# A change to a kernel

A Trainium2 kernel in raw Bass. Each change is traced through the code before it is run; then its result is given, and at the end why.

## The inputs

From the reference program:

~~~python
D_MODEL = 1024
BATCH = 1
SEQ = 512
DEPTH = 2
GRID_W = 64
CTX_LEN = 256
Q_BLOCK = 128
ROPE_BASE = 10000.0
EPS = 1e-6
NEG_INF = -1e30
MLA_HEADS = 8
MLA_Q_RANK = 256
MLA_KV_RANK = 128
MLA_NOPE = 64
MLA_ROPE = 32
MLA_V = 64
SWA_HEADS = 8
SWA_KV_HEADS = 2
SWA_DIM = 64
SWA_WINDOW = 128
NA_HEADS = 8
NA_DIM = 64
NA_KH = 8
NA_KW = 16
GQA_HEADS = 4
GQA_KV_HEADS = 2
GQA_DIM = 128
D_FF = 2816
CONV_W = 3
EVEN_MLA_IN = MLA_Q_RANK + MLA_KV_RANK + MLA_ROPE
EVEN_SWA_IN = (SWA_HEADS + 2 * SWA_KV_HEADS) * SWA_DIM
EVEN_IN = EVEN_MLA_IN + EVEN_SWA_IN
EVEN_MIX = MLA_HEADS * MLA_V + SWA_HEADS * SWA_DIM
ODD_NA_IN = 3 * NA_HEADS * NA_DIM
ODD_GQA_IN = (GQA_HEADS + 2 * GQA_KV_HEADS) * GQA_DIM
ODD_IN = ODD_NA_IN + ODD_GQA_IN
ODD_MIX = NA_HEADS * NA_DIM + GQA_HEADS * GQA_DIM
kernel_name = 'hybrid_mla_swa_natten_gqa_convffn_prefix'
~~~

The reference program's inputs, by name, type and shape:

~~~text
x: float32 [1, 512, 1024]
c: float32 [1, 1024]
ctx: float32 [1, 256, 1024]
c_ctx: float32 [1024]
ada_w: float32 [2, 1024, 6144]
ada_b: float32 [2, 6144]
pre_mix_g: float32 [2, 1024]
post_mix_g: float32 [2, 1024]
pre_ffn_g: float32 [2, 1024]
post_ffn_g: float32 [2, 1024]
ffn_up: float32 [2, 1024, 5632]
ffn_conv_w: float32 [2, 3, 2816]
ffn_conv_b: float32 [2, 2816]
ffn_down: float32 [2, 2816, 1024]
even_w_in: float32 [1, 1024, 1184]
even_w_out: float32 [1, 1024, 1024]
mla_q_norm_g: float32 [1, 256]
mla_w_uq: float32 [1, 256, 768]
mla_kv_norm_g: float32 [1, 128]
mla_w_ukv: float32 [1, 128, 1024]
swa_sink: float32 [1, 8]
odd_w_in: float32 [1, 1024, 2560]
odd_w_out: float32 [1, 1024, 1024]
na_rpb: float32 [1, 8, 15, 31]
gqa_q_g: float32 [1, 128]
gqa_k_g: float32 [1, 128]
~~~

## The kernel

This version passes the check below. Parts that the changes do not touch are left out, as marked.

~~~python
import math
from collections import namedtuple
from contextlib import ExitStack
import concourse.bass as bass
import numpy as np
from concourse import mybir
P = 128
D = 1024
LAT, CTX = 512, 256
ROWS = LAT + CTX
LT, NT = LAT // P, ROWS // P
KC = D // P
GRID_W = 64
EPS = 1e-6
NEG = -1e30
# ... lines 16 to 18 left out
EVEN_IN, ODD_IN = 1184, 2560
FF = 2816
FT = FF // P
ADA_COLS = 256
ADA_UNITS = 6 * D // ADA_COLS
ADA_FIRST = 2 * D // ADA_COLS
ADA_USES = (ADA_UNITS - ADA_FIRST) // 2
WIDE = 512
WIDES = 2 * D // WIDE
TZ_W = 2 * GRID_W - 1
GROUPS, GROUP = 4, 32
# ... lines 30 to 37 stand in the diff
        self.eng, self.sem, self.n, self.term = eng, sem, 0, 0
    def inc(self, instruction):
        instruction.then_inc(self.sem, 1)
        self.n += 1
    def wait(self):
        self.eng.wait_ge(self.sem, self.term + self.n)
def run_loop(eng, first, last, body, chain=None, growth=0):
# ... lines 45 to 49 left out
    with eng.Fori(first, last) as i:
# ... lines 51 to 54 left out
        if chain is not None:
            assert chain.n - start == growth, (chain.n - start, growth)
            chain.term, chain.n = 0, start + growth * (last - first)
class Attention:
    def __init__(self, name, heads, d, dv, tiles, mix_chunk, pairs, behind=None):
# ... lines 60 to 63 left out
        self.acols = ROWS if self.full else LAT
        self.units = [self.unit(t) for t in ([0, 4, 1, 5, 2, 3] if self.full else range(LT))]
# ... lines 66 to 68 left out
        self.preps = {"mla": [("q", halves), ("k", halves), ("x", halves)], "swa": [("q", halves), ("k", halves)],
                      "na": [("q", lat), ("k", halves)], "gqa": [("q", lat), ("k", halves), ("x", lat)]}[name]
        self.prep_at = [1, 2, 3] if self.full else [0, 1, 2]
        n = len(self.preps)
        self.first = int(name == "mla")
        follows = {"mla": 2, "na": 3}.get(name, 0)
# ... lines 75 to 82 left out
        for k, (p, u) in enumerate(self.steps):
            for x in range(2):
                self.unit_round[k, x] = r
                r += 1
            if p + 1 < pairs and u in self.prep_at[:n]:
                self.prep_round[p + 1, self.prep_at.index(u)] = r
                r += 1
            elif p + 1 == pairs and u in self.prep_at[:follows]:
                self.next_round[self.prep_at.index(u)] = r
# ... lines 92 to 103 stand in the diff
        return t, (lo, min(t + 2, LT) - lo), (LT, NT - LT)
    def prep_end(self, p):
        return self.prep_round[p, len(self.preps) - 1] + 1
    def first_step(self, p):
        return p * self.nu
def run_of(first, second):
    return [(st, k) for st in (first, second) for k in range(len(st.a.steps))]
def next_pair(st, second, p):
    if p + 1 < st.a.pairs:
        return st, p + 1
    return (second, 0) if st is not second else (None, 0)
PEStage = namedtuple("PEStage", "a begin scores probs_t pv prep prep_in")
ActStage = namedtuple("ActStage", "a begin exp probs outputs prep")
# ... lines 117 to 122 stand in the diff
    ALU, ACT, AX = mybir.AluOpType, mybir.ActivationFunctionType, mybir.AxisListType
    ds = bass.ds
    def scratch(name, shape):
        return nc.dram_tensor(name, shape, fp32)
    proj = [scratch("proj_even", [ROWS, EVEN_IN]), scratch("proj_odd", [ROWS, ODD_IN])]
    mla_q = scratch("mla_q", [ROWS, 8 * MLA_D])
    mla_kv = scratch("mla_kv", [ROWS, 8 * 2 * NOPE])
    xs = [scratch(f"x_after_{n}", [ROWS, D]) for n in ("mix0", "ffn0", "mix1")]
    mods = scratch("mods", [2, 2, 6 * D])
    toeplitz = scratch("toeplitz", [8 * 15, GRID_W * TZ_W])
    ctx = ExitStack()
    with ctx:
# ... lines 135 to 138 left out
        G_EL, Y_EL = FT * ROWS, NT * D
        arena_at = (nc.sbuf_base + 31) // 32 * 32
        arena = sb("arena", [P, G_EL + Y_EL])
        act_at = arena_at + 4 * (G_EL + Y_EL)
        act_hi, act_lo = sb("act_hi", [P, KC, ROWS], f32r), sb("act_lo", [P, KC, ROWS], f32r)
# ... lines 144 to 146 left out
        rope = {w: sb(f"rope{w}", [P, LT, 2, w]) for w in (16, 32, 64)}
        band = sb("band", [P, 9 * P])
        colmask = sb("colmask", [P, 3, WIN])
# ... lines 150 to 168 left out
        G = arena[:, 0:G_EL].rearrange("p (t r) -> p t r", t=FT)
        Y = arena[:, G_EL:G_EL + Y_EL].rearrange("p (t d) -> p t d", t=NT)
        conv_acc = arena[:, G_EL:G_EL + 2 * ROWS].rearrange("p (s r) -> p s r", s=2)
        ada_raw = arena[:, G_EL + 2 * ROWS:G_EL + 2 * ROWS + 4096].rearrange("p (s k c) -> p s k c", s=2, k=KC)
        ada_sum = arena[:, G_EL + Y_EL - 2 * ADA_COLS:].rearrange("p (v c) -> p v c", v=2)
        def kilo(n):
            return arena[:, n * D:(n + 1) * D]
# ... lines 176 to 179 left out
        wide_row = arena[:, 8 * D:10 * D]
        wide_raw = [arena[:, 14 * D + n * KC * WIDE:14 * D + (n + 1) * KC * WIDE].rearrange("p (k c) -> p k c", k=KC)
                    for n in range(2)]
        wide_raw += [nc.alloc_sbuf_tensor_at(f"wide_raw{n}", [P, KC, WIDE], fp32, offset=act_at + n * 4 * KC * ROWS)
                     for n in range(2)]
        sel = sb("sel", [P, 2, P])
        at = [arena_at]
        def split(name, shape):
            n = math.prod(shape[1:])
            t = nc.alloc_sbuf_tensor_at(name, shape, f32r, offset=at[0])
            at[0] += 4 * n
            return t
        c_at = at[0]
        at_end = c_at + 4 * 16 * ROWS
        lat_t = [split(f"latent_{x}", [P, 3, ROWS]) for x in ("hi", "lo")]
        at[0] = at_end
        cur = [(at_end - arena_at) // 4]
        def plain(n):
            v = arena[:, cur[0]:cur[0] + n]
            cur[0] += n
            assert cur[0] <= G_EL + Y_EL
            return v
        cur[0] = (c_at - arena_at) // 4
# ... lines 203 to 213 stand in the diff
        v_raw = [plain(NT * P) for _ in range(2)]
        assert cur[0] <= G_EL
        cur[0] = G_EL + 2 * 512
        bias_at = cur[0]
# ... lines 218 to 225 stand in the diff
        sunk = [[plain(ROWS + 2) for _ in range(2)] for _ in range(2)]
        cur[0] = plain_at - 2 * D
        stage = [plain(512) for _ in range(4)] + [arena[:, 8704 + i * 512:9216 + i * 512] for i in range(3)]
        early_raw = [ada_raw[:, 0], ada_raw[:, 1], arena[:, 4608:4608 + 2048].rearrange("p (k c) -> p k c", k=KC)]
        scrap = arena[:, 6912:6912 + 2 * 512]
        mla_in = [plain(MLA_IN) for _ in range(NT)]
        cur[0] = G_EL
        tmp = [plain(512) for _ in range(2)]
        assert cur[0] <= bias_at
# ... lines 235 to 261 left out
        head_in = [sem("head_in0"), sem("head_in1")]
        v_in = [sem("v_in0"), sem("v_in1")]
# ... lines 264 to 266 left out
        base_in, bias_ready = sem("base_in"), sem("bias_ready")
# ... lines 268 to 276 left out
        MLA = Attention("mla", 8, MLA_D, 64, NT, 0, 4)
        SWA = Attention("swa", 8, 64, 64, NT, 4, 4, MLA)
        NA = Attention("na", 8, 64, 64, LT, 0, 4)
        GQA = Attention("gqa", 4, 128, 128, LT, 4, 2, NA)
        ATT = [[MLA, SWA], [NA, GQA]]
        head_fills, v_fills = {"mla": 0}, {"mla": 0}
        for prev, a in ((MLA, SWA), (SWA, NA), (NA, GQA)):
            head_fills[a.name] = head_fills[prev.name] + prev.pairs // 2 * prev.load_inc
            v_fills[a.name] = v_fills[prev.name] + prev.pairs // 2 * prev.v_inc
        IN_CHUNKS = [[(0, MLA_IN, range(NT)), (MLA_IN, 512, range(NT)), (MLA_IN + 512, 256, range(NT))],
                     [(0, 512, range(LT)), (512, 512, range(NT)), (1024, 512, range(NT)),
                      (1536, 512, range(LT)), (2048, 512, range(NT))]]
        ROWT = [NT, LT]
        CVEC = [(cvec[:, :, :], C["streams"])]
        FIRST = [(ident[:, :], C["ident"]), (sel[:, :, :], C["sel"])]
        CONSTS = [(band[:, :], C["band"]), (colmask[:, :, :], C["colmask"])]
        CONSTS += [(rope[w][:, :, :, :], C[f"rope{w}"]) for w in rope]
        CONSTS += [(conv[:, :, :, :], C["conv"])]
        CONSTS += [(g_mla[:, 0:Q_RANK], I["mla_q_norm_g"].to_broadcast([P, Q_RANK])),
                   (g_mla[:, Q_RANK:], I["mla_kv_norm_g"].to_broadcast([P, KV_RANK])),
                   (g_gqa[:, 0, :], I["gqa_q_g"].to_broadcast([P, P])),
                   (g_gqa[:, 1, :], I["gqa_k_g"].to_broadcast([P, P])),
                   (sinks[:, :], I["swa_sink"].to_broadcast([P, 8]))]
# ... lines 300 to 307 left out
        PHASES = [
            ("ada", dict(t=WIDES)),
            ("norm0", dict(norm_growth(NT, 0, 1, 2), mod=0)),
            ("in0", dict(t=22, th=NT, mm=2 * accs[0] + 4 * NT, w=8, ev=accs[0] + 4 * NT,
                         st=accs[0] - NT + 4 * NT, nsq=NT)),
            ("mla", att_growth(MLA)), ("swa", att_growth(SWA)),
            ("out0", dict(mm=4 * N0, w=4, ev=2 * N0)),
            ("norm1", norm_growth(N0, 1, 1, 2)),
            ("up0", dict(t=ADA_UNITS, mm=2 * FT, w=FT, f=FT)),
            ("down0", dict(mm=FT * N0, w=FT, ev=2 * N0, g=FT)),
            ("norm2", norm_growth(NT, 1, 1, 2)),
            ("in1", dict(mm=2 * accs[1], w=10, ev=accs[1], st=accs[1], nsq=LT + NT)),
            ("na", att_growth(NA)), ("gqa", att_growth(GQA)),
            ("out1", dict(mm=4 * N1, w=4, ev=2 * N1)),
            ("norm3", norm_growth(N1, 1, 1, 1)),
            ("up1", dict(mm=2 * FT, w=FT, f=FT)),
            ("down1", dict(mm=2 * FT // 2 * N1, w=FT, ev=2 * N1, g=FT)),
            ("norm4", norm_growth(N1, 1, 0, 1)),
        ]
        BASE, total = {}, dict.fromkeys("t th mm w ev st s tt pv hd y h xl xs mod gain nm nsq f g".split(), 0)
# ... lines 328 to 345 left out
        def on_vector(layer, c, t):
            spec = IN_SPECS[layer][c]
            return bool(spec["norms"]) or (spec["rope"] is not None and t < LT)
# ... lines 349 to 355 left out
        def in_done(layer, c, x):
            n = sum(2 * len(in_tiles(layer, b)) if b < len(IN_CHUNKS[layer]) else NT for b in range(c))
            return base(f"in{layer}", "mm") + n + (len(in_tiles(layer, c)) if c < len(IN_CHUNKS[layer]) else 0) + x + 1
# ... lines 359 to 365 left out
        def turned_home(a, what, s, tiles):
            dst = {"q": qt, "k": kt, "x": xt}[what][s]
            if a.name == "na" and what == "q":
                by_column = dst[:, 0:LAT].rearrange("p (t r c) -> p r t c", t=LT, c=HALO)
                return by_column[:, 2 * tiles[0]:2 * tiles[-1] + 2]
            return dst[:, tiles[0] * P:(tiles[-1] + 1) * P]
        def turned_bank(a, what, b, n):
            if a.name == "na" and what == "q":
                return bank(b, n * P).rearrange("p (r t c) -> p r t c", t=LT, c=HALO)
# ... lines 375 to 381 left out
        def at_least(eng, sem, value):
            if not (isinstance(value, int) and value <= 0):
                eng.wait_ge(sem, value)
# ... lines 385 to 414 left out
        def last_mm(name, t):
            T = NORM_TILES[name]
            order = late_order(T) if "down" in AFTER[name] else out_order(T)
            return base(name, "mm") - len(order) + ends(order, t)
        def first_slot_free(name):
            T = NORM_TILES[name]
            order = late_order(T) if "down" in AFTER[name] else out_order(T)
            return base(name, "mm") - len(order) + max(i for i, (_, n) in enumerate(order) if n % 2 == 0) + 1
        def loads_less(u):
            return 32 * (u >= base("in1", "w"))
        TURNS_OUT = {NT: (6, 7, 9), LT: (5, 6)}
# ... lines 426 to 432 left out
        def x_source(name, t):
            k = NORMS[name][5]
            if k is None:
                return I["x"][0, t * P:(t + 1) * P, :] if t < LT else I["ctx"][0, (t - LT) * P:(t - LT + 1) * P, :]
# ... lines 437 to 440 left out
        def _(sp):
            def raw_free(u):
                at_least(sp, w_lo_done, u - 1)
            def k_unit(u, w, k0, kn, c0, cn):
# ... lines 445 to 447 left out
                if kn == 1:
                    for a, b in ((0, cn // 2), (cn // 2, cn)):
                        sp.dma_start(dst[:, 0, a:b], v[:, k0, c0 + a:c0 + b]).then_inc(w_in[u % 2], 16)
                else:
                    for a, b in ((0, kn // 2), (kn // 2, kn)):
                        sp.dma_start(dst[:, a:b, :], v[:, k0 + a:k0 + b, c0:c0 + cn]).then_inc(w_in[u % 2], 16)
# ... lines 454 to 458 left out
            def down_unit(layer, k, half, slot, at=0):
                for j in range(2):
                    src = I["ffn_down"][layer][ds((k + j) * P, P), half * 512:(half + 1) * 512]
                    sp.dma_start(w_raw[:, slot, at + j * 512:at + (j + 1) * 512], src)\
                        .then_inc((w_in_late if at else w_in)[slot], 16)
            def ada_unit(layer, g, slot):
# ... lines 465 to 467 left out
                sp.dma_start(late_bias[0:33:32, slot], b.to_broadcast([2, ADA_COLS])).then_inc(ada_in[slot], 16)
            def early_unit(i):
# ... lines 470 to 475 left out
                sp.dma_start(late_bias[0:2, slot], b.to_broadcast([2, ADA_COLS])).then_inc(early_in[slot], 16)
            def mod_loads(name):
# ... lines 478 to 481 left out
                for m, lc in enumerate((gate, scale, shift)):
                    if lc is None:
                        continue
                    for v in range(NORM_STREAMS[name]):
                        src = mods[lc[0], v:v + 1, lc[1] * D:(lc[1] + 1) * D]
                        sp.dma_start(mod_row[m][v], src.to_broadcast([P, D])).then_inc(mod_in, 16)
            def gain_loads(name):
                post, pre = NORMS[name][3:5]
                for n, g in enumerate((post, pre)):
                    if g is not None:
                        src = I[g[0]][g[1]:g[1] + 1, :]
                        src = src.to_broadcast([P, D]).rearrange("p (a c) -> p a c", a=2)
                        sp.dma_start(gain_home(name, n), src).then_inc(gain_in, 16)
            def x_moves(name, tiles):
                T, st = NORM_TILES[name], NORMS[name][6]
                for t in tiles:
# ... lines 498 to 501 left out
                        sp.wait_ge(h_scaled, base(name, "h") + t - 1)
                    elif t >= 2:
                        sp.wait_ge(x_added, base(name, "y") + t - 1)
                        q = t - 2
                        dst = out[0, q * P:(q + 1) * P, :] if st == "out" else xs[st][q * P:(q + 1) * P, :]
                        sp.dma_start(dst, x_new[q % 2]).then_inc(x_st[q % 2], 16)
# ... lines 508 to 521 stand in the diff
                def load_v(p, s):
                    v = v_raw[s].rearrange("p (t c) -> p t c", t=NT)
                    if a.name == "mla":
                        for x in range(2):
                            sp.dma_start(v[:, :, x * 64:(x + 1) * 64],
                                         rows(mla_kv, (2 * p + x) * 2 * NOPE + NOPE, NOPE)).then_inc(v_in[s], 16)
                        return
# ... lines 529 to 540 stand in the diff
                        sp.dma_start(gqa_x[s].rearrange("p (t c) -> p t c", t=LT),
                                     rows(proj[1], (2 * p + 1) * P + 1536, P, LT)).then_inc(v_in[s], 16)
                        dst, src = v, rows(proj[1], p * P + 2048 + 256, P)
                    sp.dma_start(dst, src).then_inc(v_in[s], 16)
                def load(p, s):
                    def put(dst, src):
# ... lines 547 to 549 left out
                    if a.name == "mla":
                        pe_q = x_first if p == 0 else x_raw[s].rearrange("p (t c) -> p t c", t=NT)
                        if p == 0:
                            stages_stored(sp, base("mla", "st") - 3 * NT)
                        elif p == 1:
                            sp.wait_ge(t_free, base("mla", "t"))
                        else:
                            stages_stored(sp, base("mla", "st"))
                        for x in range(2):
                            h = 2 * p + x
                            put(q[:, :, x * NOPE:(x + 1) * NOPE], rows(mla_q, h * MLA_D, NOPE))
                            for g in (2 * x, 2 * x + 1):
                                put(pe_q[:, :, g * ROPE_D:(g + 1) * ROPE_D], rows(mla_q, h * MLA_D + NOPE, ROPE_D))
                        if p == 0:
                            stages_stored(sp, base("mla", "st") - 2 * NT)
                        for x in range(2):
                            h = 2 * p + x
                            put(k[:, :, x * NOPE:(x + 1) * NOPE], rows(mla_kv, h * 2 * NOPE, NOPE))
                    elif a.name == "swa":
                        put(q, rows(proj[0], p * P + MLA_IN, P))
                        for x in range(2):
                            put(k[:, :, x * 64:(x + 1) * 64], rows(proj[0], p // 2 * 64 + MLA_IN + 512, 64))
                    elif a.name == "na":
                        put(q[:, 0:LT], rows(proj[1], p * P, P, LT))
                        put(k, rows(proj[1], p * P + 512, P))
                        if p:
                            base_loads(p)
                    else:
                        put(q[:, 0:LT], rows(proj[1], 2 * p * P + 1536, P, LT))
                        put(k, rows(proj[1], p * P + 2048, P))
# ... lines 580 to 601 left out
            sp.dma_start(wide_row[0:2, :], I["ada_b"][0:1, 0:2 * D].to_broadcast([2, 2 * D])).then_inc(wide_bias, 16)
# ... lines 603 to 622 left out
            for n, late in ((4, (3, 4)), (5, (5, 6, 7)), (6, (8, 9)), (7, (10, 11)), (8, (12, 13)), (9, (14, 15))):
# ... lines 624 to 626 left out
                if n == 6:
                    sp.wait_ge(kpe_out, 16 * NT)
                    for g in range(4):
                        sp.dma_start(pe_raw[:, :, g * ROPE_D:(g + 1) * ROPE_D],
                                     proj[0][:, Q_RANK + KV_RANK:MLA_IN].rearrange("(t p) c -> p t c", p=P))\
                            .then_inc(pe_in, 16)
            for layer in range(2):
                names = [("mla", "swa"), ("na", "gqa")][layer]
                nm, nf = ("norm1", "norm2") if layer == 0 else ("norm3", "norm4")
                if layer:
                    stages_stored(sp, base("in1", "st") + LT + 2 * NT)
# ... lines 638 to 640 left out
                if layer == 1:
                    stages_stored(sp, base("na", "st"))
                head_loads(names[1], ATT[layer][1], (names[0], ATT[layer][0]))
                if layer == 0:
                    sp.wait_ge(tz_ready, 2)
                    sp.dma_start(toeplitz[:, :].rearrange("r (c x) -> r c x", x=TZ_W),
                                 rpb[:, 0:TZ_W].unsqueeze(1).to_broadcast([8 * 15, GRID_W, TZ_W])).then_inc(tz_out, 16)
# ... lines 648 to 720 left out
        def _(pe):
            mm = nc.tensor.matmul
# ... lines 723 to 787 left out
            def into_projection():
# ... lines 789 to 794 left out
                for t in range(LT):
# ... lines 796 to 799 left out
                for t in range(1, LT):
                    part(1, t)
            last_use = [0] * 6
            def bank_free(b):
                at_least(pe, acc_evac, last_use[b])
            def unit_mm(slot, tiles, kn, n, lhs, k0, start, stop, wk0=0, after=None, before=None):
                wh = w_hi[:, slot, :]
                wl = w_lo[:, slot, :]
                for b, t in enumerate(tiles):
# ... lines 809 to 814 left out
                    for k in range(kn):
                        rows = slice(t * P, (t + 1) * P)
                        cols = slice((wk0 + k) * n, (wk0 + k + 1) * n)
                        last = three(bank(b, n), lhs[0][:, k0 + k, rows], lhs[1][:, k0 + k, rows],
# ... lines 819 to 830 left out
            def in_projection(layer):
# ... lines 832 to 836 left out
                for ci, (c0, cn, tiles) in enumerate(IN_CHUNKS[layer]):
# ... lines 838 to 855 left out
                if layer == 0:
                    pe.wait_ge(t_free, t0 + TURN0 + NT)
                    for half in range(2):
                        for kn, k0, n, u in ((2, 0, 384, u0 + 6), (1, 2, 512, u0 + 7)):
# ... lines 860 to 863 left out
                            for b in range(NT):
                                bank_free(b)
                                last_use[b] = ev + b + 1
                                for k in range(kn):
                                    rows = slice(b * P, (b + 1) * P)
                                    cols = slice(half * n, (half + 1) * n)
                                    last = three(bank(b, n), lat_t[0][:, k0 + k, rows], lat_t[1][:, k0 + k, rows],
# ... lines 871 to 875 left out
            def attention(name, a):
                R0, S0, V0, H0 = base(name, "tt"), base(name, "s"), base(name, "pv"), base(name, "hd")
                d, dv, last_step = a.d, a.dv, len(a.steps) - 1
                def turns(r, left, right):
                    for srcs, b, done, free in ((left, 6, left_done, left_free), (right, 7, right_done, right_free)):
                        at_least(pe, free, R0 + r)
# ... lines 882 to 884 left out
                def raw_tile(what, s, t):
# ... lines 886 to 889 left out
                    return (gqa_x if a.name == "gqa" else x_raw)[s][:, t * P:(t + 1) * P]
                def prep(p, i):
                    what, (left, right) = a.preps[i]
                    if a.name == "gqa" and what == "x":
                        pe.wait_ge(v_in[p % 2], v_fills[name] + (p // 2 + 1) * a.v_inc)
                    if a.name == "mla" and what == "x" and p == 0:
# ... lines 896 to 901 left out
                def scores(k):
# ... lines 903 to 905 left out
                    rows = slice(t * P, (t + 1) * P)
                    parts = []
                    for side, (key, n) in enumerate((before, behind)):
                        if n:
                            off = 512 - n * P if side == 0 else 512
                            parts.append((off, n * P, slice(key * P, (key + n) * P)))
                    def out_of(x, off, n):
                        return ps[:, 2 * x * 512 + off:2 * x * 512 + off + n]
# ... lines 914 to 921 stand in the diff
                                .then_inc(s_done, 1)
                        return
                    if a.name == "gqa":
                        for x in range(2):
                            for off, n, keys in parts:
                                last = mm(out_of(x, off, n), (qt, xt)[x][s][:, rows], kt[s][:, keys],
# ... lines 928 to 930 left out
                    rope = a.name == "mla"
                    for m, (off, n, keys) in enumerate(parts):
                        for x in range(2):
                            h = slice(64 * x, 64 * x + 64)
                            last = mm(out_of(x, off, n), qt[s][h, rows], kt[s][h, keys], start=True, stop=not rope)
                            if not rope and m == len(parts) - 1:
                                last.then_inc(s_done, 1)
                    if rope:
                        for x in range(2):
                            for m, (off, n, keys) in enumerate(parts):
# ... lines 941 to 946 stand in the diff
                    p, u = a.steps[k]
                    n = len(keys_of(a.units[u]))
                    pe.wait_ge(p_scaled, S0 + 2 * k + x + 1)
                    v = (sunk if a.name == "swa" else biased)[k % 2][x][:, ROWS - n * P:ROWS]
                    srcs = [v[:, c * P:(c + 1) * P] for c in range(n)]
                    turns(a.unit_round[k, x], srcs[:(n + 1) // 2], srcs[(n + 1) // 2:])
                def pv(k):
# ... lines 954 to 959 left out
                    if u == 0:
                        pe.wait_ge(v_in[s], v_fills[name] + (p // 2 + 1) * a.v_inc)
                        at_least(pe, o_lo, OL0 + H0 + (p - 1 if a.name == "na" else p))
                    v = v_raw[s].rearrange("p (t c) -> p t c", t=NT)
                    for c, key in enumerate(keys):
                        for x in range(2):
                            if a.name == "gqa":
                                o, w = bank(4 + x), v[:, key, :]
                            else:
                                b = 4 + s if a.name == "na" else 4
                                o = ps[64 * x:64 * x + 64, b * 512:b * 512 + a.acols]
                                w = v[:, key, 0:64] if a.name == "swa" else None if a.name == "na" else\
                                    v[:, key, 64 * x:64 * x + 64]
                            if a.name == "na":
                                tile = v_win[s][:, key] if key < WIN_TILES else v[:, LT + key - WIN_TILES]
                                last = mm(on_grid(o, t * HALO, HALO), tile[:, 64 * x:64 * x + 64],
                                          pt[k % 2][x][:, c, :].rearrange("p (r c) -> p r c", c=HALO),
                                          start=c == 0, stop=c == len(keys) - 1)
                                continue
                            last = mm(o[:, t * P:(t + 1) * P], w, pt[k % 2][x][:, c, :],
                                      start=c == 0, stop=c == len(keys) - 1)
                    last.then_inc(pv_done, 1)
                def begin():
# ... lines 983 to 990 left out
                    at_least(pe, acc_evac, base(name, "ev"))
                def free_scores(k):
# ... lines 993 to 996 left out
                    at_least(pe, mx_done, S0 + 2 * k)
# ... lines 998 to 1023 left out
            def out_first(layer, t):
                name = f"out{layer}"
                u = base(name, "w")
                if t == 0:
                    weights(u)
                    pe.wait_ge(o_lo, OL0 + base(("swa", "gqa")[layer], "hd"))
# ... lines 1030 to 1053 left out
            def feed_up(layer):
# ... lines 1055 to 1073 left out
                def three_moving(o, s_hi, s_lo, m_hi, m_lo, start, stop):
                    mm(o, s_hi, m_hi, start=start, stop=False)
                    mm(o, s_hi, m_lo, start=False, stop=False)
                    return mm(o, s_lo, m_hi, start=False, stop=stop)
                def product(half, slot):
# ... lines 1079 to 1081 left out
                    regions = [(bank(b + 2 * half), slice(0, LAT))]
                    if full:
                        regions.append((bank(b + 1, CTX, CTX * half), slice(LAT, ROWS)))
                    for k in range(KC):
                        for wt, m, st, sp_ in ((wh, act_hi, k == 0, False), (wh, act_lo, False, False),
                                               (wl, act_hi, False, k == KC - 1)):
                            for o, rows in regions:
                                last = mm(o, wt[:, k, :], m[:, k, rows], start=st, stop=sp_)
                    last.then_inc(mm_done, 1)
                def last_product(slot):
# ... lines 1092 to 1105 left out
                    for half in range(2):
                        passes(half, range(KC // 2, KC), bank(b + 2 * half), slice(0, LAT)).then_inc(mm_done, 1)
# ... lines 1108 to 1137 left out
            def feed_down(layer):
# ... lines 1139 to 1146 left out
                def late(t, n, stop):
                    pe.wait_ge(w_lo_done, U0 + split_place(n) + 1)
                    pe.wait_ge(g_lo, G0 + split_place(n) + 1)
                    s, at, k0 = late_home(n)
# ... lines 1151 to 1186 left out
            mm(bank(0, 2)[0:2, :], silu[:, 0, 0:2], silu[:, 0, 0:2], start=True, stop=True).then_inc(pv_done, 1)
# ... lines 1188 to 1207 left out
        def _(act):
# ... lines 1209 to 1426 left out
            def next_split(norm_name, name, n):
                act.wait_ge(mm_done, base(name, "mm") if n else first_slot_free(norm_name))
# ... lines 1429 to 1456 left out
            def feed_down(layer):
# ... lines 1458 to 1485 left out
                for n in (20, 21):
                    act.wait_ge(w_in_late[n % 2], 32 * (layer + 1))
                    s, at, k0 = late_home(n)
                    A(w_hi[:, s, at:at + 1024], w_raw[:, s, at:at + 1024], ACT.Copy).then_inc(w_hi_done, 1)
# ... lines 1490 to 1513 left out
        def _(dve):
# ... lines 1515 to 1533 left out
            def late_evac(r, slot, use):
                dve.wait_ge(t_done, r + 1)
                at_least(dve, ada_out[slot], (use - 1) * 16)
                for v, half, row, cols in ADA_QUARTERS:
                    to = slice(32 * v, 32 * v + 1)
# ... lines 1539 to 1591 left out
            def shift_h(name, q, h):
                dve.wait_ge(h_scaled, base(name, "h") + q + 1)
                V.tensor_add(h, h, mod_row[2][q // LT]).then_inc(h_ready, 1)
# ... lines 1595 to 1606 left out
            def norm(name, late=None):
# ... lines 1608 to 1610 left out
                def gate(t):
                    dve.wait_ge(sum_y, Y0 + t + 1)
                    V.tensor_mul(Y[:, t, 512:1024], bank(t), mod_row[0][t // LT][:, 512:1024]).then_inc(acc_evac, 1)
# ... lines 1614 to 1711 left out
            def in_projection(layer):
# ... lines 1713 to 1725 left out
                for c in range(len(IN_CHUNKS[layer])):
                    if layer == 0 and c:
                        if c == 2:
                            for b in range(NT):
                                dve.wait_ge(t_hi, base("in0", "th") + b + 1)
                                r = base("in0", "t") + TURN0 + b
                                rows = slice(b * P, (b + 1) * P)
# ... lines 1733 to 1750 left out
            def attention(name, a):
# ... lines 1752 to 1759 left out
                def minima(k, x):
# ... lines 1761 to 1772 left out
                    if a.name == "na":
                        if u == 0:
                            dve.wait_ge(bias_ready, 2 * p + x + 1)
# ... lines 1776 to 1844 left out
            def feed_up(layer):
# ... lines 1846 to 1851 left out
                def tile(i, k, size, ada=int(full)):
# ... lines 1853 to 1869 left out
                    V.tensor_mul(dst[:, 0:LAT], c[:, 0:LAT], bank(3 * k + 2)).then_inc(gated, 1)
# ... lines 1871 to 1888 left out
            def feed_down(layer):
# ... lines 1890 to 1921 left out
                for n in (20, 21, 17, 18, 19):
                    s, at, k0 = late_home(n)
# ... lines 1924 to 1942 left out
            def wide_bias_add(n):
                dve.wait_ge(t_done, n + 1)
                row = wide_row[:, n * WIDE:(n + 1) * WIDE]
                V.tensor_add(row, bank(6 + n % 2, WIDE), row).then_inc(t_free, 1)
# ... lines 1947 to 1964 left out
            attention_stages(attention("mla", MLA), attention("swa", SWA))
# ... lines 1966 to 1971 left out
            attention_stages(attention("na", NA), attention("gqa", GQA))
# ... lines 1973 to 1978 left out
        def _(pool):
            Q = nc.gpsimd
# ... lines 1981 to 1986 left out
            def root(dst, src, n, sem_):
                own.inc(Q.tensor_scalar(dst, src, 1.0 / n, EPS, ALU.mult, ALU.add))
                own.wait()
                ins = Q.tensor_tensor(dst, dst, mhalf[:, 0:dst.shape[1]], ALU.pow)
# ... lines 1991 to 1995 left out
            def norm(name):
# ... lines 1997 to 2001 left out
                def root_y(t):
                    pool.wait_ge(sum_y, Y0 + t + 1)
                    r = rsy[:, t:t + 1]
                    own.inc(Q.tensor_scalar(r, ssy[:, 0, t:t + 1], ssy[:, 1, t:t + 1], D * EPS, ALU.add, ALU.add))
                    own.wait()
                    Q.tensor_tensor(r, r, mhalf[:, 0:1], ALU.pow).then_inc(rs_y, 1)
# ... lines 2008 to 2033 left out
            def in_projection(layer):
# ... lines 2035 to 2038 left out
                def rs(c, x):
                    _, _, _, nsq = in_counts(layer, c, x)
                    pool.wait_ge(squares, nsq + 1)
                    at = 0
                    groups = [(Q_RANK, 1), (KV_RANK, 1)] if layer == 0 else [(P, len(IN_SPECS[layer][c]["norms"]))]
                    for k, (w, cnt) in enumerate(groups):
                        root(rsh[:, nsq % 2, at:at + cnt], ssh[:, nsq % 2, at:at + cnt], w,
                             head_rs if k == len(groups) - 1 else None)
                        at += cnt
                def store(c, x, t):
# ... lines 2049 to 2054 left out
                    if layer == 0 and c == 0:
                        pool.dma_start(proj[0][t * P:(t + 1) * P, Q_RANK + KV_RANK:MLA_IN],
                                       mla_in[t][:, Q_RANK + KV_RANK:MLA_IN]).then_inc(kpe_out, 16)
                        return
                    if layer == 0 and c >= 3:
                        dst, at = ((mla_q, mla_kv)[(c - 3) % 2], (c - 3) // 2 * n)
                    else:
                        dst, at = proj[layer], IN_CHUNKS[layer][c][0]
                    pool.dma_start(dst[t * P:(t + 1) * P, at:at + n], stage[st % STAGES][:, 0:n])\
# ... lines 2064 to 2074 left out
                        if normed and x == len(tiles) - 1:
                            store(c, x, t)
                        ada(u, first + x)
                for c in range(len(IN_CHUNKS[layer])):
                    if layer == 0 and c:
                        for b in range(NT):
# ... lines 2081 to 2099 stand in the diff
                    n = len(keys_of(a.units[u]))
                    for x in range(2):
                        pool.wait_ge(rc_done, S0 + 2 * k + x + 1)
                        v = (sunk if a.name == "swa" else biased)[k % 2][x][:, ROWS - n * P:ROWS]
                        Q.tensor_scalar(v, v, rinv[:, k % 2, x:x + 1], 1.0, ALU.mult, ALU.mult).then_inc(p_scaled, 1)
                    if a.name == "na" and p + 1 < a.pairs and u < 2:
                        mask(p + 1, u)
            Q.memset(rpb[:, :], 0.0).then_inc(tz_ready, 1)
# ... lines 2108 to 2110 left out
            Q.tensor_scalar(rpb[:, :], rpb[:, :], 1.0 / NA.scale, 1.0, ALU.mult, ALU.mult).then_inc(tz_ready, 1)
            in_projection(0)
            attention("mla", MLA)
            attention("swa", SWA)
# ... lines 2115 to 2124 left out
            attention("na", NA)
            attention("gqa", GQA)
# ... lines 2127 to 2136 left out
def shape_constants():
# ... lines 2138 to 2140 left out
    pos = np.arange(LAT)
    for w in (16, 32, 64):
        d = 2 * w
        freqs = f32(10000.0) ** (-np.arange(d // 4, dtype=f32) * f32(4.0) / f32(d))
        rows, cols = (pos // GRID_W).astype(f32), (pos % GRID_W).astype(f32)
        ang = np.concatenate([rows[:, None] * freqs, cols[:, None] * freqs], axis=-1).astype(f32)
        t = np.stack([np.cos(ang), np.sin(ang)], axis=1)
        tables[f"rope{w}"] = np.ascontiguousarray(t.reshape(LT, P, 2, w).transpose(1, 0, 2, 3)).astype(f32)
    q, k = np.arange(P)[:, None], np.arange(P)[None, :]
    zero, neg = f32(0), f32(NEG)
# ... lines 2151 to 2153 left out
    for t in (0, 1, 3):
        c = t * HALO + np.arange(P)[:, None] % HALO
        start = np.clip(c - 8, 0, GRID_W - 16)
        kc = WIN_AT[t] + np.arange(WIN)[None, :]
        masks.append(np.where((kc >= start) & (kc < start + 16), zero, neg))
    tables["colmask"] = np.stack(masks, axis=1).astype(f32)
    return tables
def kernel(**inputs):
# ... lines 2162 to 2164 left out
    arrays, I, C = {}, {}, {}
# ... lines 2166 to 2175 left out
    out = nc.dram_tensor("out_0", (1, LAT, D), mybir.dt.float32, kind="ExternalOutput").ap()
# ... lines 2177 to 2179 left out
~~~

## The check

Each version is built for the chip and then run in the instruction-level simulator with its race detector on. The run must end, and the outputs must be finite and agree with the reference within bounds. A version can fail by a data race, a semaphore race, a deadlock, NaN or inf, wrong values, a read of memory that it has not written, or a refusal by the build. The simulator fills memory that was never written with NaN and refuses most reads of bytes that still belong to an earlier tile.

## Change 1, to the kernel above

~~~diff
--- before.py
+++ after.py
@@ -30,8 +30,8 @@
 WIN, HALO = 32, 16
 WIN_AT = (0, 8, 24, 32)
 WIN_KIND = (0, 1, 1, 2)
-BASE_W = WIN + HALO
-WIN_TILES = 2 * LT
+WIN_TILES = 2 * LT - 1
+HALF = HALO // 2
 STAGES = 7
 class Chain:
     def __init__(self, eng, sem):
@@ -92,12 +92,12 @@
                 r += 1
         self.rounds = r
         self.load_inc = 16 * {"mla": 8, "swa": 3, "na": 2, "gqa": 2}[name]
-        self.v_inc = 16 * {"mla": 2, "swa": 1, "na": 4 * LT + 1, "gqa": 2}[name]
+        self.v_inc = 16 * {"mla": 2, "swa": 1, "na": 8 + 1, "gqa": 2}[name]
     def unit(self, t):
         if self.name in ("mla", "gqa"):
             return (t, (0, 3), (3, 3)) if t < LT else (t, (4, 1), (5, 1))
         if self.name == "na":
-            return t, (2 * t, 2), (WIN_TILES, NT - LT)
+            return t, (WIN_AT[t] // 8, 2), (WIN_TILES, NT - LT)
         if t >= LT:
             return t, (LT, 0), (LT, NT - LT)
         lo = max(t - 1, 0)
@@ -117,6 +117,8 @@
 DveStage = namedtuple("DveStage", "a begin minima probs reciprocal outputs prep")
 def keys_of(unit):
     _, (a, n), (b, m) = unit
+    if b == WIN_TILES:
+        return [a, a + 2, b, b + 1]
     return [*range(a, a + n), *range(b, b + m)]
 def build(nc, I, C, out):
     fp32, f32r = mybir.dt.float32, mybir.dt.float32r
@@ -203,11 +205,12 @@
         qt = [plain(ROWS) for _ in range(2)]
         kt = [plain(ROWS) for _ in range(2)]
         xt = [plain(ROWS) for _ in range(2)]
-        pe_kt = plain(ROWS)
         pt = [[plain(ROWS).rearrange("p (t r) -> p t r", r=P) for _ in range(2)] for _ in range(2)]
         biased = [[plain(ROWS + 2) for _ in range(2)] for _ in range(2)]
+        base_at = cur[0]
+        pe_kt = plain(ROWS)
         plain_at = (at_end - arena_at) // 4
-        assert cur[0] <= plain_at
+        assert cur[0] <= plain_at and base_at + 2 * 23 * WIN <= plain_at
         cur[0] = plain_at
         q_raw = [plain(NT * P) for _ in range(2)]
         k_raw = [plain(NT * P) for _ in range(2)]
@@ -218,8 +221,8 @@
         na_bias = [[plain(3 * 8 * WIN).rearrange("p (m n) -> p m n", m=3) for _ in range(2)] for _ in range(2)]
         v_win = [plain(WIN_TILES * P).rearrange("p (t c) -> p t c", c=P) for _ in range(2)]
         gqa_x = [arena[:, cur[0] - (2 - n) * WIN_TILES * P:][:, 0:LT * P] for n in range(2)]
-        na_base = pe_kt.rearrange("p (x r j) -> p x r j", x=2, j=BASE_W)
-        cur[0] -= 2 * NT * P
+        na_base = arena[:, base_at:base_at + 2 * 23 * WIN].rearrange("p (s r j) -> p s r j", s=2, j=WIN)
+        cur[0] = G_EL + Y_EL - 2 * NT * P
         x_raw = [plain(NT * P) for _ in range(2)]
         cur[0] = bias_at
         pe_raw, x_first = pt[1][1], pt[1][0]
@@ -508,14 +511,12 @@
                     if t < T:
                         sp.dma_start(x_in[t % 2], x_source(name, t)).then_inc(x_ld[t % 2], 16)
             def base_loads(p):
-                at_least(sp, bias_ready, 2 * p)
-                x0 = GRID_W - 1 - HALO
-                for x in range(2):
-                    for rq in range(8):
-                        row = (2 * p + x) * 15 + 7 - rq
-                        src = toeplitz[row:row + 8, x0:x0 + HALO * (TZ_W - 1)]\
-                            .rearrange("r (c j) -> c r j", j=TZ_W - 1)[:, :, 0:BASE_W]
-                        sp.dma_start(na_base[rq * HALO:(rq + 1) * HALO, x], src).then_inc(base_in, 16)
+                at_least(sp, bias_ready, 2 * p - 2)
+                for rq in range(8):
+                    row = 2 * p * 15 + 7 - rq
+                    src = bass.AP(toeplitz, row * GRID_W * TZ_W + GRID_W - 1 - HALO // 2,
+                                  [[TZ_W - 1, HALO], [GRID_W * TZ_W, 23], [1, WIN]])
+                    sp.dma_start(na_base[rq * HALO:(rq + 1) * HALO, p % 2], src).then_inc(base_in, 16)
             def head_loads(name, a, before):
                 def rows(src, c, n, tiles=NT):
                     return src[0:tiles * P, c:c + n].rearrange("(t p) c -> p t c", p=P)
@@ -529,12 +530,11 @@
                     if a.name == "swa":
                         dst, src = v[:, :, 0:64], rows(proj[0], p // 2 * 64 + MLA_IN + 640, 64)
                     elif a.name == "na":
-                        grid = proj[1][0:LAT, p * P + 1024:p * P + 1024 + P]\
-                            .rearrange("(a r c) d -> r c a d", a=2, c=GRID_W)
-                        for t in range(LT):
-                            for r in range(4):
-                                sp.dma_start(v_win[s][r * WIN:(r + 1) * WIN, 2 * t:2 * t + 2, :],
-                                             grid[r, WIN_AT[t]:WIN_AT[t] + WIN]).then_inc(v_in[s], 16)
+                        values = proj[1][0:LAT, p * P + 1024:p * P + 1024 + P]
+                        for r in range(8):
+                            src = bass.AP(values.tensor, values.offset + r * GRID_W * ODD_IN,
+                                          [[ODD_IN, HALO], [8 * ODD_IN, WIN_TILES], [1, P]])
+                            sp.dma_start(v_win[s][r * HALO:(r + 1) * HALO], src).then_inc(v_in[s], 16)
                         dst = v[:, LT:NT]
                         src = proj[1][LAT:ROWS, p * P + 1024:p * P + 1024 + P].rearrange("(t p) c -> p t c", p=P)
                     else:
@@ -914,8 +914,8 @@
                     if a.name == "na":
                         for x in range(2):
                             h = slice(64 * x, 64 * x + 64)
-                            mm(out_of(x, 512 - 2 * P, 2 * P).rearrange("p (r c) -> p r c", c=WIN), qt[s][h, rows],
-                               on_grid(kt[s][h, 0:LAT], WIN_AT[t], WIN), start=True, stop=True)
+                            mm(out_of(x, 512 - 2 * P, 2 * P).rearrange("p (b r c) -> p b r c", b=2, c=HALO), qt[s][h, rows],
+                               key_grid(kt[s][h, 0:LAT], WIN_AT[t]), start=True, stop=True)
                         for x in range(2):
                             h = slice(64 * x, 64 * x + 64)
                             mm(out_of(x, 512, CTX), qt[s][h, rows], kt[s][h, LAT:ROWS], start=True, stop=True)\
@@ -941,6 +941,9 @@
                                 g = slice((2 * x + m) * ROPE_D, (2 * x + m + 1) * ROPE_D)
                                 last = mm(out_of(x, off, n), xt[s][g, rows], pe_kt[g, keys], start=False, stop=True)
                             last.then_inc(s_done, 1)
+                def key_grid(rows, c0):
+                    both = rows.rearrange("p (r c) -> p r c", c=GRID_W)[:, :, c0:c0 + WIN]
+                    return both.rearrange("p r (b c) -> p b r c", b=2)
                 def on_grid(rows, c0, n):
                     return rows.rearrange("p (r c) -> p r c", c=GRID_W)[:, :, c0:c0 + n]
                 def probs_t(k, x):
@@ -2081,19 +2084,27 @@
                             ada(2 * c, b)
                     chunk(c, 2 * c + 1)
                     if layer and c == 0:
+                        hide_edges()
                         for x in range(2):
                             mask(0, x)
                 if layer == 0:
                     for c, u, first in ((3, 6, 0), (4, 7, 0), (5, 6, NT), (6, 7, NT)):
                         chunk(c, u, first)
             def mask(p, x):
-                pool.wait_ge(base_in, (p + 1) * 2 * 8 * 16)
-                for m in range(3):
-                    at = (HALO, HALO // 2, 0)[m]
-                    last = Q.tensor_add(na_bias[p % 2][x][:, m, :].rearrange("p (r j) -> p r j", j=WIN),
-                                        na_base[:, x, :, at:at + WIN],
-                                        colmask[:, m, :].unsqueeze(1).to_broadcast([P, 8, WIN]))
+                pool.wait_ge(base_in, (p + 1) * 8 * 16)
+                strip = na_base[:, p % 2, 15 * x:15 * x + 8]
+                for m, to, n, at in ((0, 0, HALO, HALF), (0, HALO, HALF, HALO + HALF), (1, 0, HALO, 0),
+                                     (1, HALO, HALO, HALO), (2, HALF, HALF, 0), (2, HALO, HALO, HALF)):
+                    dst = na_bias[p % 2][x][:, m, :].rearrange("p (b r j) -> p b r j", b=2, j=HALO)
+                    last = Q.tensor_add(dst[:, to // HALO, :, to % HALO:to % HALO + n], strip[:, :, at:at + n],
+                                        colmask[:, m, to:to + n].unsqueeze(1).to_broadcast([P, 8, n]))
                 last.then_inc(bias_ready, 1)
+            def hide_edges():
+                for s in range(2):
+                    for x in range(2):
+                        for m, b, at in ((0, 1, HALF), (2, 0, 0)):
+                            dst = na_bias[s][x][:, m, :].rearrange("p (b r j) -> p b r j", b=2, j=HALO)
+                            Q.memset(dst[:, b, :, at:at + HALF], NEG)
             def attention(name, a):
                 S0 = base(name, "s")
                 for k, (p, u) in enumerate(a.steps):
~~~

### Trace

1. Hunks in diff order.
 - Constants: `BASE_W` goes, `WIN_TILES` goes from 8 to 7, `HALF` = 8.
 - `v_inc` for na becomes 16*9; `unit` starts at `WIN_AT[t] // 8`; `keys_of` steps by two.
 - Arena: `pe_kt` moves behind `biased`, `pt` and `biased` slide down 768 floats, and `na_base` gets two slots of 23*32 floats at `base_at`. `v_win` shrinks and `x_raw` is pinned to the arena's end.
 - `base_loads`: 8 DMAs instead of 16, slot `p % 2`, wait `bias_ready >= 2p-2`.
 - `load_v` for na: 8 overlapping window DMAs.
 - Scores: output order (b r c), read through `key_grid`.
 - Pool: `hide_edges`, six adds in `mask`, `base_in` wait of (p+1)*128.

2. Key tiles. The starts are 0, 1, 3, 4, so the keys are 0,2 / 1,3 / 3,5 / 4,6, then 7 and 8. `v_win` has tiles 0..6, and tile i holds columns 8i..8i+15 at partition r*16+c. For t=1 the chunks are columns 8..23 and 24..39, which are tiles 1 and 3. Keys 7 and 8 select `v[:, LT]` and `v[:, LT+1]`. Other attentions have b of 3, 4 or 5, never 7. The value mapping holds.

3. Scores. Does the column order match? The output column is b*128 + r*16 + c, and `key_grid` gives [64, 2, 8, 16] with steps 16, 64, 1. Each 128-column chunk transposes to partition r*16+c, as step 2 needs. The output is 256 floats inside one bank. `key_grid` is defined before `scores` is called. This closes.

4. Values of the bias. The source start is 55 + 126c + j, so the relative column is j-8-c.
 - m=0 needs j=w+8: w 0..15 reads 8..23, and w 16..23 reads 24..31.
 - m=1 needs j=w: 0..15 and 16..31.
 - m=2 needs j=w-8: w 8..15 reads 0..7, and w 16..31 reads 8..23.
 - The edges are w 24..31 for m=0 and 0..7 for m=2. The t=0 window reaches column 22 at most, and the t=3 window starts at 40 = 32+8. `hide_edges` writes NEG exactly there.
 - Strip rows 0..7 serve x=0 and 15..22 serve x=1. For p=3, rq=0 the last row is 97+22 = 119, inside 120.
 The arithmetic is right.

5. Values DMA counts. Eight window loads plus one context load make nine increments of 16, equal to `v_inc`. For r=7, tile 6, c=15 the row is 7*64+48+15 = 511, in bounds. Each row group lands on 16 leading partitions. Closed.

6. Upper arena. `bias_at` = 16896+1024 = 17920; `na_bias` ends at 20992; `v_win` ends at 20992+1792 = 22784, under 23040. `gqa_x` begins at 20992 and 21888, 512 long each. `x_raw` begins at 23040-1536 = 21504, the same address as before, since the old cursor was 23040. It fits.

7. Lower arena. `c_at` is the arena's start, and `plain_at` = 16*768 = 12288. qt, kt and xt end at 4608, `pt` at 7680, and `biased` at 7680+3080 = 10760 = `base_at`. `na_base` slot 0 is 10760..11496 and slot 1 is 11496..12232. The assertion 12232 <= 12288 passes, so the build does not object. But who else writes these floats?

8. `cur[0] = plain_at - 2 * D` gives 10240, and `stage = [plain(512) for _ in range(4)]` gives 10240, 10752, 11264 and 11776. Slot 0 of `na_base` therefore lies in stage[1] and stage[2]; slot 1 lies in stage[2] and stage[3]. The old `na_base` was `pe_kt` at 4608..5376, below every stage (the other three start at 8704). The sharing is new.

9. Are the stages live when the base is? in0 adds 18-6+24 = 36 stage uses, so in1 begins at st 36, and 36 % 7 = 1. Chunk 0 of in1 (four tiles) uses stages 1, 2, 3, 4. Chunk 1 (six tiles) uses 5, 6, 0, 1, 2, 3 as st 40..45. On Pool, after `chunk(c, 2 * c + 1)` with c=0, the code runs `hide_edges()` and `mask(0, x)`, which wait `base_in >= 128` and read `na_base[:, 0]`. The base for pair 0 has to be in memory then, in the middle of in1.

10. Could something keep the writer of st 43 (stage[1]) behind those reads? Reuse of that stage needs the store of st 36, which Pool issues in chunk 0, ahead of the mask. The store's completion says nothing about the mask's twelve additions. `bias_ready` increments only after each mask half, and its printed waits are in the DVE's na attention and in `base_loads`. PE can run chunk 1 while Pool sits in the mask. The evacuation into stage[1] and the Pool read of the same floats then have no edge. The evacuation's wait lines are left out, but the diff adds none there, and the old placement needed none.

11. The other side is as exposed: the pair 0 base DMA against st 36 and 37, which write stage[1] and stage[2]. The call is in left-out lines. Issued before those evacuations, its bytes are overwritten; issued later, it needs a wait on the stage stores. Either way step 10 remains. The Trainium skill (The Big Picture) says engines run in parallel unless a semaphore orders them, and calls unsynchronised access to the same memory a hazard.

12. `base_loads(p)` ordering. The old wait of 2p meant mask(p-1) had finished. The new 2p-2 lets pair 2 be issued once mask(0) is done, while mask(1) waits for 256 on the same `base_in`. If pair 1's eight DMAs are not all complete, pair 2's increments can fill the count. The Trainium skill (DMA: Bandwidth & Descriptors) warns of exactly two in-flight DMAs sharing one semaphore. Queue order gives no completion order. Whether a left-out head-load wait separates them cannot be seen. It is a second suspicion, of a semaphore race, and later in the run.

13. Moved tiles in layer 0. `pe_kt` is now 10760..11528, also in stage[1] and stage[2], and the MLA loads for pair 0 are allowed while later in0 stages remain (`base("mla", "st") - 3 * NT`). The write of `pe_kt` sits in left-out lines, so this stays open. `pe_raw` now lies at 6912..7680 over `scrap`, which is fixed at 6912..7936; formerly only 7680..7936 overlapped. Its order also rests on left-out waits.

14. Weighing. The tile maps, bias arithmetic, bounds and space hold, so no build refusal or plain wrong indexing is expected. The strongest fault is steps 8 to 10: the new base strip shares floats with stages that in1 rotates through while Pool reads it. The shared `base_in` count ranks after it. The forecast is a data race on the arena.

Verdict before the run: it fails with a data race (chance of passing: 14 in 100).

### Result

The version failed with a data race.

~~~text
RaceCondition: Single-core race (core 0)
WRITE(arena) without proper synchronization with prior op READ(arena) which is PE instruction #730, but this WRITE is only synchronized with PE instructions through #679. The current op is SDMA packets on HWDGE queue of SP (qSPDynamicHW) engines 0,1,2,3,4,5,6,7,8,9,10,11,12,13,14,15 (#74 on engine 0).
Prior Instruction I-1845 :  PE Matmult out=[dt.float32@ps_set+265216:[[4096, 32], [1, 256]]] in=[dt.float32@arena_set+6144:[[23040, 128], [1, 256]], dt.float32@silu_set+192:[[256, 128], [1, 32]]] start_tensor_calc=False stop_tensor_calc=True tile_size=(128, 32) tile_position=(0, 64) 
Current Instruction I-167 :  SP DMACopy out=[dt.float32@arena_set+6144:[[23040, 128], [128, 6], [1, 32]]] in=[dt.float32@mla_q_set+64:[[768, 128], [98304, 6], [1, 32]]] queue=qSPDynamicHW mode=Copy oob_is_err=True cce_op=AluOpType.bypass single_packet=False ant_dge_precooked=True  update:S[head_in0]+=16
~~~

## Trying a fix

The write is the pair 0 load of `pe_q`, `x_first`, from `mla_q` at 64 (head 0, `NOPE`). Moving `pe_kt` behind `biased` lowered `pt` by 768: `x_first`, `pt[1][0]`, fell from 6912 to 6144. `early_raw[2]` stays at 4608..6656; its k=6 block starts at 4608+6*256 = 6144, which PE #730 reads with `silu`. The load is ordered only through #679. Step 13 checked `pe_raw` but missed this.

Restoring `pe_kt` cures this and `pe_raw` over `scrap`. Steps 8 to 12 show two more faults: strips under live stages, and pair 2's increments able to complete pair 1's `base_in` count. Waiting for `2 * p` orders each load behind the preceding mask, making the second slot needless; one strip of 23*32 = 736 floats fits in `pe_kt`.

~~~diff
--- before.py
+++ after.py
@@ -206,10 +206,9 @@
         kt = [plain(ROWS) for _ in range(2)]
         xt = [plain(ROWS) for _ in range(2)]
+        pe_kt = plain(ROWS)
         pt = [[plain(ROWS).rearrange("p (t r) -> p t r", r=P) for _ in range(2)] for _ in range(2)]
         biased = [[plain(ROWS + 2) for _ in range(2)] for _ in range(2)]
-        base_at = cur[0]
-        pe_kt = plain(ROWS)
         plain_at = (at_end - arena_at) // 4
-        assert cur[0] <= plain_at and base_at + 2 * 23 * WIN <= plain_at
+        assert cur[0] <= plain_at and 23 * WIN <= ROWS
         cur[0] = plain_at
         q_raw = [plain(NT * P) for _ in range(2)]
@@ -222,5 +221,5 @@
         v_win = [plain(WIN_TILES * P).rearrange("p (t c) -> p t c", c=P) for _ in range(2)]
         gqa_x = [arena[:, cur[0] - (2 - n) * WIN_TILES * P:][:, 0:LT * P] for n in range(2)]
-        na_base = arena[:, base_at:base_at + 2 * 23 * WIN].rearrange("p (s r j) -> p s r j", s=2, j=WIN)
+        na_base = pe_kt[:, 0:23 * WIN].rearrange("p (r j) -> p r j", j=WIN)
         cur[0] = G_EL + Y_EL - 2 * NT * P
         x_raw = [plain(NT * P) for _ in range(2)]
@@ -512,10 +511,10 @@
                         sp.dma_start(x_in[t % 2], x_source(name, t)).then_inc(x_ld[t % 2], 16)
             def base_loads(p):
-                at_least(sp, bias_ready, 2 * p - 2)
+                at_least(sp, bias_ready, 2 * p)
                 for rq in range(8):
                     row = 2 * p * 15 + 7 - rq
                     src = bass.AP(toeplitz, row * GRID_W * TZ_W + GRID_W - 1 - HALO // 2,
                                   [[TZ_W - 1, HALO], [GRID_W * TZ_W, 23], [1, WIN]])
-                    sp.dma_start(na_base[rq * HALO:(rq + 1) * HALO, p % 2], src).then_inc(base_in, 16)
+                    sp.dma_start(na_base[rq * HALO:(rq + 1) * HALO], src).then_inc(base_in, 16)
             def head_loads(name, a, before):
                 def rows(src, c, n, tiles=NT):
@@ -2093,5 +2092,5 @@
             def mask(p, x):
                 pool.wait_ge(base_in, (p + 1) * 8 * 16)
-                strip = na_base[:, p % 2, 15 * x:15 * x + 8]
+                strip = na_base[:, 15 * x:15 * x + 8]
                 for m, to, n, at in ((0, 0, HALO, HALF), (0, HALO, HALF, HALO + HALF), (1, 0, HALO, 0),
                                      (1, HALO, HALO, HALO), (2, HALF, HALF, 0), (2, HALO, HALO, HALF)):
~~~

Every lower-arena tile returns to its address in the passing kernel, so `x_first` clears `early_raw[2]` and the strip clears all seven stages. The strip uses 736 of the 768 floats the old base held; eight loads per pair still match the mask's count of 128. The wait of `2 * p` is the original one. The main remaining risk is `hide_edges`, which writes both `na_bias` slots before any `base_in` wait, and left-out readers of the new column order. Chance of passing: 82 in 100.

The patched version passed the check.

The patch cures the fault: the run confirms that the reported race is gone, though the patched version was not run on a chip. It gives up the second slot, so a pair's base load can no longer overlap the preceding mask. "Two more faults" overstates steps 8 to 12, whose races no run showed. "`pe_raw` over `scrap`" is not cured: 7680..7936 is shared again, as in the passing kernel. No run tested the `2 * p` hunk alone.

## Why change 1 failed

The deciding rule is the race detector's demand that a write be ordered after a prior read of the same bytes. Before the change disjoint addresses kept it. The load's printed wait, `stages_stored(sp, base("mla", "st") - 3 * NT)`, concerns stage stores, not the reader of the early weights.

A chip would be exposed too: the Trainium skill's The Big Picture has engines run in parallel unless a semaphore orders them, so rope data could replace weights before the matmul reads them.

The trace in hindsight. The outcome was right by a wrong cause. Steps 8 to 10 decided it with `na_base` against the stages; the reported race is `x_first` against `early_raw[2]`. Step 14 is false in "The strongest fault is steps 8 to 10" only as the cause of this failure: the run stopped at a layer 0 load, before `in1`, and so did not refute the race of those steps. Step 1 had the 768-float slide, and step 13 followed `pe_kt` and `pe_raw` but not `x_first`.

Steps 10, 11 and 13 rest on left-out waits, and no run showed their races. The patched version lacks the stage overlap, since `na_base` is again in `pe_kt`, at 4608..5344. It also lacks step 12's doubt: with `2 * p`, `mask(p-1)` has already waited for all earlier `base_in` counts. Its pass supports the maps of steps 2 to 5 in the simulator.

To carry over. When a tile moves within an arena carved by a running cursor, recompute the address of every later tile and alias, and compare each with the other views of the arena, such as `early_raw`, whose reads and writes its waits do not cover.
